# A change to a kernel

A Trainium2 kernel in raw Bass. Each change is traced through the code before it is run; then its result is given, and at the end why.

## The inputs

From the reference program:

~~~python
D_MODEL = 2048
BATCH = 1
SEQ = 256
DEPTH = 2
N_A = DEPTH // 2
N_B = DEPTH - N_A
SSM_WIDTH = D_MODEL
SSM_GROUP = 16
SSM_GROUPS = SSM_WIDTH // SSM_GROUP
SSM_STATE = 64
N_HEADS = 16
N_KV = 4
HPG = N_HEADS // N_KV
HEAD_DIM = D_MODEL // N_HEADS
ATT_WIDTH = N_HEADS * HEAD_DIM
N_BRANCH = 3
CMP_LEN = 32
CMP_STRIDE = 16
SEL_LEN = 64
SEL_TOPK = 16
WINDOW = 512
WIN_QBLOCK = 128
SEL_QCHUNK = 32
SEL_BONUS = 1e3
NEG = -1e30
EPS = 1e-6
DEPTH_2 = 1
GDN_HEADS = 8
GDN_HEAD_DIM = 128
GDN_WIDTH = GDN_HEADS * GDN_HEAD_DIM
GDN_CONV = 4
GDN_CHUNK = 64
MOBA_HEADS = 8
MOBA_HEAD_DIM = 128
MOBA_WIDTH = MOBA_HEADS * MOBA_HEAD_DIM
MOBA_BLOCK = 256
MOBA_TOPK = 3
MOBA_Q_CHUNK = 16
REL_BUCKETS = 32
REL_MAX_DIST = 2048
D_FF = ((8 * D_MODEL // 3 + 255) // 256) * 256
PROJ_SPLITS = (GDN_WIDTH,) * 4 + (GDN_HEADS,) * 2 + (MOBA_WIDTH,) * 3 + (D_MODEL,) * 2
D_PROJ = sum(PROJ_SPLITS)
RMS_EPS = 1e-6
NEG_INF = -1e30
_drawn_inputs = setup_inputs
def setup_inputs(seed=0):
    out = dict(first_inputs(seed))
    for name, value in second_inputs(seed + 1).items():
        if name != "x":
            out[name + "_2"] = value
    return out
def setup_inputs(seed=0):
    import zlib
    import numpy as np
    out = dict(_drawn_inputs(seed))
    spreads = {}
    factors = {'norm_g': 8.0,
     'mod_b': 8.0,
     'ssm_lam_re': 8.0,
     'ssm_b_glu': 8.0,
     'kv_norm_g': 8.0,
     'kv_mod_b': 8.0,
     'cmp_pe': 8.0,
     'cmp_b1': 8.0,
     'cmp_b2': 26.499,
     'q_norm_w_2': 6.084,
     'k_norm_w_2': 5.703}
    for name, (base, spread) in spreads.items():
        noise = np.random.default_rng([zlib.crc32(name.encode()), seed]).standard_normal(out[name].shape)
        drawn = base * np.exp(spread * noise) if base else spread * noise
        out[name] = __import__('jax').numpy.asarray(drawn.astype(out[name].dtype))
    for name, factor in factors.items():
        out[name] = (out[name] * factor).astype(out[name].dtype)
    return out
~~~

## The kernel

This version passes the check below. Parts that the changes do not touch are left out, as marked.

~~~python
import math
from contextlib import ExitStack
import numpy as np
import concourse.bass as bass
import concourse.mybir as mybir
F32 = mybir.dt.float32
ALU = mybir.AluOpType
ACT = mybir.ActivationFunctionType
AX_X = mybir.AxisListType.X
ds = bass.ds
P = 128
T = 256
# ... lines 13 to 56 left out
MIXED = ("u", "z", "glu", "out", "kv", "q")
# ... lines 58 to 60 left out
ROWS = ("mod0", "z")
# ... lines 62 to 76 left out
TURNS = {n: 4 * k for k, n in enumerate(m for m in MIXED if m not in ROWS)}
def build(nc, t):
    ctx = ExitStack()
    with ctx:
# ... lines 81 to 106 left out
        bank = [ctx.enter_context(nc.psum_tensor(f"bank{k}", [P, 512], F32)) for k in range(RING)]
        aux = ctx.enter_context(nc.psum_tensor("aux", [P, 2048], F32))
# ... lines 109 to 133 left out
        acc_ready = sem("acc_ready")
        acc_used = sem("acc_used")
# ... lines 136 to 232 left out
        def dense(pe, name, act, kd=KD, ready=None):
# ... lines 234 to 243 left out
            if name not in TURNS:
# ... lines 245 to 310 left out
        ACC = {n: (B(1, 0, 1024) if n == "q" else E[:, 0:1024] if n == "u" else E[:, 1024:2048])
               .rearrange("p (b x n) -> p b x n", b=2, x=2) for n in TURNS}
        MOD_BANK = {n: 2 + k % 2 for k, n in enumerate(TURNS)}
        MOD_AT = {n: T if n == "u" else 0 for n in TURNS}
        def mod_pair(dve, name, i, k):
            slots, acc = mod_slots(name, i, k), ACC[name]
            dve.wait_ge(acc_used, 2 * i + TURNS[name] + k + 1)
            for n, r in slots:
                wait_landed(dve, n, r)
            s0, s1 = (n % RING for n, _ in slots)
            for j in range(KD):
                at = slice(SLOT_COLS * j, SLOT_COLS * j + SLOT_COLS)
                w, a = ring[:, s0:s1 + 1:s1 - s0, at], acc[:, k % 2]
                if j == 0:
                    nc.vector.tensor_scalar(a, w, c_act[:, j:j + 1], None, ALU.mult)
                else:
                    nc.vector.scalar_tensor_tensor(a, w, c_act[:, j:j + 1], a, ALU.mult, ALU.add)
                if j < KD - 1:
                    dve.drain()
            dve.drain().then_inc(acc_ready, 1)
            for s in (s0, s1):
                nc.vector.nop().then_inc(slot_free[s], 1)
        def mod_columns(pe, name, i, k):
# ... lines 334 to 336 left out
            pe.wait_ge(acc_ready, 2 * i + TURNS[name] + k + 1)
# ... lines 338 to 341 left out
            last.then_inc(acc_used, 1)
        def dve_mods(dve, name):
            with dve.Fori(0, 2) as i:
                for k in range(2):
                    mod_pair(dve, name, i, k)
            dve_mod_bias(dve, name)
        def dve_mod_bias(dve, name):
            dve.wait_ge(acc_used, TURNS[name] + 6)
            at = 4 * PAIRS[name]
            nc.vector.tensor_tensor(mod[:, at:at + 16], A(MOD_BANK[name], MOD_AT[name], 16), col("mod_b", at, 16), ALU.add)
            dve.drain()
# ... lines 353 to 564 left out
        def dve_residual(dve, name, out, gate):
            def body(i, k):
                if name in TURNS and k % 2 == 0:
                    mod_pair(dve, name, i, k // 2)
# ... lines 569 to 581 left out
            if name in TURNS:
                dve_mod_bias(dve, name)
# ... lines 584 to 814 left out
        def pe_mod0(pe):
            pe.nop().then_inc(acc_used, 2)
# ... lines 817 to 907 left out
        bu_used = sem("bu_used")
# ... lines 909 to 1042 left out
            nc.scalar.activation(COS[b % 2], PH, ACT.Sin, scale=TURN / 2)
            act.drain()
            nc.scalar.activation(COS[b % 2], COS[b % 2], ACT.Square)
            act.drain()
            nc.scalar.activation(COS[b % 2], COS[b % 2], ACT.Copy, scale=-2.0, bias=1.0).then_inc(trig_ready, 1)
        def z_place(b):
            m = b // 2
            i, k = m // 4, m % 4
            n, r = place("z", i, k)
            return i, k, n, m, *row_place(m)
        z_rows = bank[1][:]
        def row_place(m):
            return BASE["z"] + 4 * (m % 4 // 2) + 1 + m % 2, 2 * (m // 4)
        def act_ssm(act):
            def finish(b):
                act.wait_ge(ysum_ready, b + 1)
                nc.scalar.activation(u_all[:, b, :], u_all[:, b, :], ACT.Gelu_apprx_tanh).then_inc(y_kept, 1)
            for b in range(SBLOCKS):
                if b + 1 < SBLOCKS:
                    act_trig(act, b + 1)
                if b:
                    finish(b - 1)
                if b % 2:
                    i, k, n, m, row, turn = z_place(b)
                    s = product_ready(act, "z", i, k)
                    nc.scalar.copy(z_all[:, 2 * m:2 * m + 2, :],
                                   bank[s][:].rearrange("p (f n) -> p f n", f=2)).then_inc(slot_free[s], 1)
                    act.wait_ge(rows_ready_m, MOD0 + m + 1)
                    act.wait_ge(cols_ready, MOD0 + m)
                    nc.scalar.copy(rstd[:], z_rows[:, 0:SLOT_COLS]).then_inc(slot_free[row % RING], 1)
            finish(SBLOCKS - 1)
            act.drain()
            nc.scalar.activation(B(1), B(1), ACT.Silu).then_inc(z_kept, 1)
        def pe_ssm(pe):
            def inputs(b):
                pe.wait_ge(bu_used, b + 1)
                for r in range(2):
                    for s in range(2):
                        for k in range(4):
                            rows = slice(32 * k, 32 * k + 32)
                            at = P * (2 * s + r)
                            last = nc.tensor.matmul(A(k, P * r, P), BT[rows, b, at:at + P], u_all[rows, b, P * s:P * s + P],
                                                    start=s == 0, stop=s == 1)
                last.then_inc(bu_ready, 1)
            def outputs(b):
                pe.wait_ge(turned, b + 1)
                pe.wait_ge(z_sined, b + 1)
                if b:
                    pe.wait_ge(ysum_ready, b)
                y = bank[2][:, 0:T]
                zc, zs = planes(ZC), planes(ZS)
                for k in range(4):
                    rows = slice(32 * k, 32 * k + 32)
                    nc.tensor.matmul(y[rows, 0:P], K0[rows, 32 * b:32 * b + 32], u_all[rows, b, 0:P], start=True, stop=False)
                for m, (c, z, r) in enumerate(((CA_RE, zc, 0), (CA_RE, zs, 1), (CA_IM, zs, 0), (CA_IM, zc, 1))):
                    for k in range(4):
                        rows, at = slice(32 * k, 32 * k + 32), 32 * (4 * b + k)
                        nc.tensor.matmul(y[rows, 1:P], c[:, at:at + 32], z[:, k, r, 0:P - 1], start=False, stop=m == 3)
                for m, (c, z, r) in enumerate(((C_RE, zc, 0), (C_RE, zs, 1), (C_IM, zs, 0), (C_IM, zc, 1))):
                    for k in range(4):
                        rows, at = slice(32 * k, 32 * k + 32), 32 * (4 * b + k)
                        last = nc.tensor.matmul(y[rows, P:2 * P], c[:, at:at + 32], z[:, k, r, :], start=m == 0, stop=m == 3)
                last.then_inc(y_ready, 1)
            pe.wait_ge(u_drained, 8)
            inputs(0)
            for b in range(SBLOCKS):
                if b:
                    outputs(b - 1)
                if b and b + 1 < SBLOCKS:
                    inputs(b + 1)
                i, k, n, m, row, turn = z_place(b)
                if b % 2 == 0:
                    slot_ready(pe, "z", i, k)
                dense_piece(n % RING, hT, KD * (b % 2), KD)
                if b % 2 == 0:
                    if m:
                        old, old_turn = row_place(m - 1)
                        wait_free(pe, old + RING, old_turn)
                        mod_row_columns(rstd[:], z_rows[:, 256 + 2 * m - 2:256 + 2 * m])
                    wait_landed(pe, row, turn)
                    wait_free(pe, row, turn)
                    mod_rows(row, z_rows[:, 0:SLOT_COLS])
                if b == 0:
                    mod_columns(pe, "u", 1, 1)
                    inputs(1)
            outputs(SBLOCKS - 1)
            wait_free(pe, row + RING, turn)
            mod_row_columns(rstd[:], z_rows[:, 256 + 14:256 + 16])
        def dve_turns(dve, b):
            dve.wait_ge(turns_ready, b + 1)
            nc.vector.tensor_scalar(ROUNDED, PH, ROUND, ROUND, ALU.add, ALU.subtract).then_inc(rounded, 1)
        def dve_ssm(dve):
            v = nc.vector
            def finish(b):
                dve.wait_ge(y_ready, b + 1)
                v.scalar_tensor_tensor(u_all[:, b, :], u_all[:, b, :], col("ssm_d", b, 1), bank[2][:, 0:T],
                                       ALU.mult, ALU.add).then_inc(ysum_ready, 1)
            dve_turns(dve, 1)
            for b in range(SBLOCKS):
                z, ms, zc = planes(Z[b % 2]), planes(MS), planes(ZC)
                w = aux[:].rearrange("p (k x n) -> p k x n", k=4, x=4)[:, :, 0:2, :]
                co, si = COS[b % 2], NSIN[b % 2]
# ... lines 1145 to 1150 stand in the diff
                v.tensor_tensor(z, w, both(co), ALU.mult).then_inc(bu_used, 1)
                dve.drain()
                v.tensor_tensor(z[:, :, 0, :], z[:, :, 0, :], ms[:, :, 1, :], ALU.subtract)
                v.tensor_tensor(z[:, :, 1, :], z[:, :, 1, :], ms[:, :, 0, :], ALU.add)
                dve.drain()
                for k in range(4):
                    m = mag2[:, 4 * b + k:4 * b + k + 1].to_broadcast([P, P])
                    for r in range(2):
                        v.tensor_tensor_scan(z[:, k, r, :], m, z[:, k, r, :], 0.0, ALU.mult, ALU.add)
                if b + 2 < SBLOCKS:
                    dve_turns(dve, b + 2)
                dve.drain()
                if b:
                    finish(b - 1)
                co3 = co.rearrange("p (k n) -> p k n", k=4)
                v.tensor_tensor(zc[:, :, 0, :], z[:, :, 0, :], co3, ALU.mult)
                v.scalar_tensor_tensor(zc[:, :, 1, :], z[:, :, 1, :], -1.0, co3, ALU.mult, ALU.mult)
                dve.drain().then_inc(turned, 1)
            finish(SBLOCKS - 1)
        def dve_z_bias(dve):
            dve.wait_ge(cols_ready, MOD0 + 8)
            at = 4 * PAIRS["z"]
            nc.vector.tensor_tensor(mod[:, at:at + 16], z_rows[:, 256:272], col("mod_b", at, 16), ALU.add)
            dve.drain()
        def pool_ssm(pool):
            g = nc.gpsimd
            def turns_of(b):
                if b:
                    pool.wait_ge(trig_ready, b)
                f = turns[:, 4 * b:4 * b + 4].rearrange("p (a o) -> p a o", o=1).to_broadcast([P, 4, P])
                even = cst("iota").rearrange("p (o c s) -> p o s c", o=1, s=2)[:, :, 0, :].to_broadcast([P, 4, P])
                g.tensor_tensor(PH.rearrange("p (k n) -> p k n", k=4), f, even, ALU.mult)
                pool.drain().then_inc(turns_ready, 1)
                pool.wait_ge(rounded, b + 1)
                g.tensor_tensor(PH, PH, ROUNDED, ALU.subtract).then_inc(frac_ready, 1)
            pool.wait_ge(angle_ready, 1)
            pool.wait_ge(x_in, 32)
            pool.wait_ge(h_ready, 4)
            for b in range(2):
                turns_of(b)
            for b in range(SBLOCKS):
                if b + 2 < SBLOCKS:
                    turns_of(b + 2)
                pool.wait_ge(turned, b + 1)
                if b:
                    pool.wait_ge(y_ready, b)
                g.tensor_tensor(planes(ZS), planes(Z[b % 2]), both(NSIN[b % 2]), ALU.mult)
                pool.drain().then_inc(z_sined, 1)
        def act_glu(act):
            s_all = tiles(B(2))
            def body(i, k):
                s = product_ready(act, "glu", i, k)
                for f in range(2):
                    at = 2 * k + f
                    o = COL["b_glu"][0] + at
                    last = nc.scalar.activation(s_all[:, ds(8 * i + at, 1), :].rearrange("p a n -> p (a n)"),
                                                bank[s][:, T * f:T * f + T], ACT.Sigmoid,
                                                bias=cols[:, ds(8 * i + o, 1)])
                last.then_inc(slot_free[s], 1)
            steps(act, "glu", body)
        def dve_glu(dve):
            for s in range(DENSE["glu"]):
                if s % 2 == 0:
                    mod_pair(dve, "glu", s // 4, s // 2 % 2)
                if s == 0:
                    dve_z_bias(dve)
                    dve.wait_ge(yz_ready, 1)
                n, r = place("glu", s // 4, s % 4)
                dve.wait_ge(slot_free[n % RING], r + n // RING + 2)
                nc.vector.tensor_tensor(B(2, 512 * s, 512), B(2, 512 * s, 512), B(1, 512 * s, 512),
                                        ALU.mult).then_inc(glu_ready, 1)
            dve_mod_bias(dve, "glu")
        def pool_glu(pool):
            pool.wait_ge(y_kept, SBLOCKS)
            pool.wait_ge(z_kept, 1)
            nc.gpsimd.tensor_tensor(B(1), B(1), B(0), ALU.mult).then_inc(yz_ready, 1)
        KC, VC, KS, KW = (B(4, 1024 * k, 1024) for k in range(4))
        v_row = E[:].rearrange("p (b t n) -> p b t n", b=2, t=TT)
        cmp_in = [[B(5, 2048 * k + 1024 * h, 1024) for h in range(2)] for k in range(2)]
        q_all = tiles(B(0))
        zn = arena[:, 4096:4 * 4096].rearrange("p (j n) -> p j n", n=T)
        hid = W[:, 0:120].rearrange("p (k n) -> p k n", k=2)
        kcT = W[:, 128:188]
        vcr = W[0:NCMP, 256:768]
        gates = small[:, 0:96].rearrange("p (t n) -> p t n", t=TT)
        qg = B(5, 0, 1024).rearrange("p (h n) -> p h n", h=4)
        vg = W[:, 1024:1536].rearrange("p (b t n) -> p b t n", b=2, t=TT)
        vcg = W[0:NCMP, 1536:1664]
        SS, PP, PT = B(5, 1024, 1024), B(5, 2048, 1024), B(5, 3072, 1024)
        mx, rc = small[:, 96:100], small[:, 100:104]
        cmp_ready = sem("cmp_ready")
        hid_act = sem("hid_act")
        cmp_out = sem("cmp_out")
        kc_kept = sem("kc_kept")
        vc_kept = sem("vc_kept")
        gates_ready = sem("gates_ready")
        gates_summed = sem("gates_summed")
        gates_raw = sem("gates_raw")
        folds_ready = sem("folds_ready")
        gate_fold, gate_rows = W[:, 1920:1984], W[:, 1664:1920]
        beta_fold, beta_rows = W[:, 1536:1568], W[:, 1280:1536]
        gates_kept = sem("gates_kept")
        group_staged = sem("group_staged")
        s_ready = sem("s_ready")
        s_shifted = sem("s_shifted")
        e_ready = sem("e_ready")
        p_ready = sem("p_ready")
        pT_ready = sem("pT_ready")
        pT_kept = sem("pT_kept")
        o_ready = sem("o_ready")
        o_used = sem("o_used")
        att_ready = sem("att_ready")
        def dve_norm1(dve):
            dve_rstd(dve, 1)
            dve_modulated(dve, tiles(B(0)), col("kv_norm_g"), KSC, KSH)
            dve_mods(dve, "kv")
            dve_modulated(dve, hT[:], col("norm_g", 16, 16), SC1, SH1)
        def act_kv(act):
            drain_to(act, "kv", tiles(B(4)))
            def body(i, k):
                s = product_ready(act, "kvrow", i, k)
                nc.scalar.copy(v_row[:, k // 2, :, SLOT_COLS * (k % 2):SLOT_COLS * (k % 2) + SLOT_COLS],
                               bank[s][:].rearrange("p (t n) -> p t n", t=TT)).then_inc(slot_free[s], 1)
            steps(act, "kvrow", body)
        def dve_cmp_in(dve):
            wait_drained(dve, "kv")
            for k, src in ((0, KC), (1, VC)):
# ... lines 1278 to 2560 left out
            pe.wait_ge(mix_ready, 1)
            pe_late_residual(pe, "out2", tiles(B(0)), o_halves, OUT2_H)
            pe_ffn(pe)
        @block.scalar
        def _(act):
            act_start(act)
            act_ssm_params(act)
            act_mean_square(act, B(2))
            act_mod0(act)
            act_u(act, 0)
            act_trig(act, 0)
            act_u(act, 4)
            act_ssm(act)
            act_glu(act)
            act_residual(act, "out", tiles(B(3)), 1)
            act_kv(act)
            act_cmp(act)
            drain_to(act, "q", q_all, ACT.Copy, SCALE)
            act_gates_raw(act)
            act_zc(act)
            act_attend(act)
            act_late_residual(act, "o", tiles(B(2)), 2)
            act_final0(act)
            for s in range(LCOUNT["gdn"]):
                act_raw(act, s)
                if s == AHEAD - 1:
                    act_beta_raw(act)
                if s == AHEAD:
                    act_beta(act)
                    act_conv(act, 0)
                if s == 3:
                    act_beta_cum(act)
                    act_beta_wide(act, 0)
                if s == 4:
                    act_beta_wide(act, 1)
                    act_beta_exps(act)
                    act_conv(act, 1)
                    act_decay(act)
                if s == 5:
                    act_qk_roots(act, 0)
                    act_qk_roots(act, 1)
                if s == 6:
                    act_conv(act, 2)
                if s == 7:
                    act_qk_roots(act, 2)
                    act_conv(act, 3)
                if s == 8:
                    act_qk_roots(act, 3)
            act_conv(act, 4)
            act_conv(act, 5)
            for s in range(LCOUNT["za"]):
                late_drain(act, "za", s, two_tiles(za, s), ACT.Silu)
            act_qkb(act)
            act_scan(act)
            act_norms(act)
            for s in range(1, LCOUNT["gb"]):
                late_keep(act, "gb", s)
                late_act(act, "gb", s - 1, two_tiles(gb_all, s - 1), ACT.Sigmoid)
            late_act(act, "gb", 3, two_tiles(gb_all, 3), ACT.Sigmoid)
            act_moba(act)
            act_mix(act)
            act_late_residual(act, "out2", tiles(B(2)), 3)
            act_ffn(act)
        @block.gpsimd
        def _(pool):
            pool_ssm(pool)
            pool_glu(pool)
            pool_squares(pool, "out")
            pool_attend(pool)
            pool_squares(pool, "o")
            pool_squares(pool, "out2")
        @block.vector
        def _(dve):
            dve_start(dve)
            dve_ssm_params(dve)
            dve.wait_ge(c_ready, 1)
            dve_ssm_matrices(dve)
            for step in range(3, STEPS):
                dve_norm0(dve, step)
            nc.vector.nop().then_inc(h_ready, 4)
# ... lines 2641 to 2647 stand in the diff
            dve_residual(dve, "out", tiles(B(3)), GT0)
            dve_norm1(dve)
            dve_cmp_in(dve)
            dve_cmp(dve)
            dve_mods(dve, "q")
            dve_zc(dve)
            dve_attend(dve)
            nc.vector.tensor_tensor(gain[:], col("final_g"), col("mix_g"), ALU.mult)
            dve_late_residual(dve, "o", tiles(B(1)), o_halves, tiles(B(2)), GT1, gain)
            dve_final0(dve)
            dve_fold_beta(dve)
            dve_conv(dve, 0)
            dve_beta(dve)
            dve_conv(dve, 1)
            dve_beta_sums(dve)
            dve_decay(dve)
            dve_conv(dve, 2)
            dve_qk(dve, 0)
            dve_qk(dve, 1)
            dve_conv(dve, 3)
            dve_qk(dve, 2)
            dve_qk(dve, 3)
            dve_heads(dve)
            dve_conv(dve, 4)
            dve_conv(dve, 5)
            dve_solve(dve)
            dve_scan(dve)
            dve_norms(dve)
            dve_qkb(dve)
            dve_moba(dve)
            dve_mix(dve)
            dve_late_residual(dve, "out2", tiles(B(0)), o_halves, tiles(B(2)), None, col("ffn_g"))
            dve_ffn(dve)
def constants():
    i = np.arange(P)
    con = {
        "ident": np.eye(P),
        "causal": np.concatenate([np.zeros((P, P)), np.where(i[None, :] <= i[:, None], 0, NEG)], 1),
        "cum": (i[:, None] // CH == i[None, :] // CH) & (i[:, None] <= i[None, :]),
        "same": i[:, None] // CH == i[None, :] // CH,
        "decay_neg": np.where((i[:, None] // CH == i[None, :] // CH) & (i[:, None] <= i[None, :]), 0, NEG),
        "strict": i[:, None] % CH < np.arange(CH)[None, :],
    }
    tok = np.arange(TT)[None, :, None] * P + i[:, None, None]
    seen = (np.arange(NCMP) * CMP_STRIDE + CMP_LEN - 1)[None, None, :] <= tok
    con["cmp_neg"] = np.where(seen, 0, NEG).reshape(P, -1)
    con["cmp_one"] = seen.reshape(P, -1)
    flips = np.concatenate([con["ident"][::-1], con["causal"][::-1, P:]], 1).astype(np.float32)
    con["iota"] = np.broadcast_to(np.arange(T), (P, T))
    con = np.concatenate([np.asarray(con[n], np.float32) for n, _ in CONSTS], 1)
    eye = np.zeros((P, 16, CH), np.float32)
    for p in range(P):
        for c in range(16):
            eye[p, c, 16 * (p % 4) + c] = 1
    dist = np.maximum(T - 1 - np.arange(512), 0)
    d = dist.astype(np.float32)
    ratio = np.log(np.maximum(d, np.float32(16)) / np.float32(16)) / np.float32(math.log(2048 / 16))
    large = np.minimum(16 + (ratio * np.float32(16)).astype(np.int32), 31)
    bucket = np.where(dist < 16, dist, large)
    onehot = (np.arange(32)[:, None] == bucket[None, :]).astype(np.float32)
    return np.ascontiguousarray(con), eye, onehot, flips
def ring_tiles(x, w_qg, w_in, kv):
    def cut(w):
        return w.reshape(-1, P, w.shape[1] // SLOT_COLS, SLOT_COLS).transpose(2, 1, 0, 3).reshape(w.shape[1] // SLOT_COLS, P, -1)
    def part(w, first, name):
        return cut(w[:, first:first + SLOT_COLS * (COUNT | LCOUNT)[name]])
    z_first = D + 48
    zs = cut(w_qg[:, z_first + D:z_first + 3 * D])
    return {
        "mod": cut(np.concatenate([x["mod_w"][0], x["kv_mod_w"], x["mod_w"][1]], 1)),
        "uk": x["ssm_w_in"][0][:, 0:D // 2].reshape(STEPS, 2, P, D // 2).transpose(0, 2, 1, 3).reshape(STEPS, P, -1),
        "u": cut(x["ssm_w_in"][0][:, D // 2:D]), "z": cut(x["ssm_w_in"][0][:, D:2 * D]),
        "glu": cut(x["ssm_w_glu"][0]), "out": cut(x["ssm_w_out"][0]),
        "kv": cut(kv[:, 0:D]), "kvrow": part(kv, D, "kvrow"),
        "cmp": x["cmp_w1"].reshape(2, CMP_LEN, P, P).transpose(0, 2, 1, 3).reshape(2, P, -1),
        "q": cut(w_qg[:, 0:D]), "zc": part(w_qg, z_first, "zc"),
        "zs": zs.reshape(2, 4, 2, P, SLOT).swapaxes(0, 1).reshape(16, P, SLOT),
        "o": cut(x["nsa_w_o"][0]), "gdn": part(w_in, 0, "gdn"), "za": part(w_in, 3072, "za"),
        "qb": part(w_in, 4112, "qb"), "kb": part(w_in, 4112 + D // 2, "kb"), "vb": part(w_in, 6160, "vb"),
        "ga": part(w_in, 7184, "ga"), "gb": part(w_in, 9232, "gb"), "gb2": part(w_in, 9232 + D // 2, "gb2"),
# ... lines 2728 to 2787 left out
~~~

## The check

Each version is built for the chip and then run in the instruction-level simulator with its race detector on. The run must end, and the outputs must be finite and agree with the reference within bounds. A version can fail by a data race, a semaphore race, a deadlock, NaN or inf, wrong values, a read of memory that it has not written, or a refusal by the build. The simulator fills memory that was never written with NaN and refuses most reads of bytes that still belong to an earlier tile.

## Change 1, to the kernel above

~~~diff
--- before.py
+++ after.py
@@ -1145,6 +1145,8 @@
                 dve.wait_ge(trig_ready, b + 1)
                 dve.wait_ge(bu_ready, b + 1)
                 dve.wait_ge(frac_ready, min(b + 2, SBLOCKS))
+                if b == 1:
+                    dve_mod_bias(dve, "u")
                 v.tensor_tensor(ms, w, both(si), ALU.mult)
                 if b > 1:
                     dve.wait_ge(z_sined, b - 1)
@@ -2641,7 +2643,8 @@
             dve_k0(dve)
             nc.vector.nop().then_inc(bu_used, 1)
             dve_turns(dve, 0)
-            dve_mods(dve, "u")
+            for p in range(4):
+                mod_pair(dve, "u", p // 2, p % 2)
             dve_ssm(dve)
             dve_glu(dve)
             dve.wait_ge(x_again, 32)
~~~

### Trace

1. The diff, hunk by hunk.
   - Hunk 1, in `dve_ssm`: at `b == 1`, after the waits on `trig_ready`, `bu_ready` and `frac_ready`, it adds `dve_mod_bias(dve, "u")`. This waits on `acc_used`, reads `A(MOD_BANK["u"], MOD_AT["u"], 16)` and writes 16 columns of `mod`.
   - Hunk 2, in the vector block: `dve_mods(dve, "u")`, a `Fori` over `i` plus the bias, becomes four unrolled `mod_pair` calls. These touch `acc_used`, `acc_ready`, `slot_free` and `ACC["u"] = E[:, 0:1024]`.

2. Do the unrolled calls keep the same indices? `p // 2, p % 2` gives (0,0), (0,1), (1,0), (1,1), the order of the old loop. `TURNS["u"]` is 0, since `u` is the first mixed name not in `ROWS`. The waits on `acc_used` are 1, 2, 3, 4. `pe_mod0` starts it at 2, and each `mod_columns` adds 1. `acc_ready` still reaches 4. `i` is now a Python int; `dve_glu` already calls `mod_pair` that way with `s // 4`. The count closes.

3. Which wait left the front of `dve_ssm`? The old bias did `dve.wait_ge(acc_used, TURNS[name] + 6)`, that is 6: the initial 2 plus four `mod_columns`. It therefore held DVE until the fourth, `mod_columns(pe, "u", 1, 1)`, had finished. The last `mod_pair` only needs 4, which is two `mod_columns`. DVE now enters trip `b = 0` with `mod_columns` (1,0) and (1,1) possibly outstanding.

4. Can the new place of the wait hang? PE at `b == 0` runs `inputs(0)`, the dense piece, `mod_rows`, `mod_columns(pe, "u", 1, 1)`, then `inputs(1)`. `inputs(1)` waits for `bu_used` 2, which is the nop plus DVE's trip 0. Trip 0 needs `bu_ready` 1, from `inputs(0)`. Trip 1 needs `bu_ready` 2, after `mod_columns` (1,1) on PE, so `acc_used` 6 follows. No cycle appears.

5. Is the bias value still intact at `b == 1`? `MOD_BANK["u"]` is 2 and `MOD_AT["u"]` is 256, so it reads columns 256 to 271 of bank 2 of `aux`. `inputs(b)` writes `A(k, P * r, P)`, columns 0 to 255 of banks 0 to 3. A `start` there clears written bits, not data, as the Trainium skill's PSUM page states. The columns survive `inputs(1)`, and `inputs(2)` waits for `bu_used` 3, which comes after the bias. The read is of sound data and meets no PE write to `aux`.

6. What does trip 0 read while PE may run `mod_columns`? `w = aux[:].rearrange("p (k x n) -> p k x n", k=4, x=4)[:, :, 0:2, :]` covers columns 0 to 255 of all four banks, bank 2 among them. `v.tensor_tensor(ms, w, both(si), ALU.mult)` and `v.tensor_tensor(z, w, both(co), ALU.mult)` both read it. The waits in front are `trig_ready` 1, `bu_ready` 1 and `frac_ready` 2.

7. Does any of those come after `mod_columns` (1,1)? `bu_ready` 1 is incremented by the last matmul of `inputs(0)`, earlier on PE. `trig_ready` 1 comes from `act_trig(act, 0)`, before `act_ssm`. `frac_ready` 2 comes from Pool's `turns_of(1)`, which needs `trig_ready` 1 and `rounded` 2, the latter from `dve_turns(dve, 1)`. None passes through PE's `b == 0` step after `inputs(0)`.

8. Is there an order the other way? `mod_columns` (1,1) waits for `acc_ready` 4, incremented by the last `mod_pair` just before `dve_ssm`. Nothing makes it wait for `bu_used` 2; only `inputs(1)`, issued after it, does. The body lines 338 to 341 are left out, but the bias reads bank 2 under `acc_used`, so its matmuls write there.

9. Does the disjoint column range save it? The PSUM page says TensorE writing and VectorE reading one bank and quadrant collide even at different columns, and the read returns wrong data. The DVE read spans 128 partitions, so every quadrant is shared. The removed wait was the only printed order between the two. Later trips are clear: the last `u` columns precede `inputs(1)`, hence `bu_ready` 2.

10. Does trip 0 also overwrite `E[:, 0:1024]`, read by `mod_columns`? The places of `MS`, `Z` and `ZC` are left out, so this stays undecided.

11. Weighing: counts, deadlock and the late bias hold. The unordered pair is PE's `mod_columns(pe, "u", 1, 1)` writing `aux` bank 2 against DVE's trip 0 reading that bank. The forecast is a data race in the form of a PSUM bank conflict; some doubt remains over whether the accesses are flagged at disjoint columns.

Verdict before the run: it fails with a data race (chance of passing: 24 in 100).

### Result

The version failed with a data race.

~~~text
PsumBankConflict: PSUM bank conflict (core 0): PE WRITE(aux) and the earlier DVE READ(aux) both use PSUM bank 6, partitions 0-31, and nothing orders them: the earlier instruction is DVE instruction #172 and engine PE is only synchronized with DVE instructions through #169.
Prior Instruction I-13794 : DVE TensorTensor out=[dt.float32@xT_set:[[4096, 128], [1, 1024]]] in=[dt.float32@aux_set:[[2048, 128], [512, 4], [1, 256]], dt.float32@W_set+512:[[2048, 128], [128, 4], [0, 2], [1, 128]]] op=AluOpType.mult  update:S[bu_used]++1
Current Instruction I-1859 :  PE Matmult wait:S[acc_ready]>=4 out=[dt.float32@aux_set+1292:[[2048, 128], [1, 1]]] in=[dt.float32@ones_set:[[128, 128], [1, 1]], dt.float32@E_set+512:[[2048, 128], [1, 128]]] start_tensor_calc=True stop_tensor_calc=True tile_size=(128, 128) tile_position=(0, 0) 
~~~

## Why change 1 failed

Another version passed the same check. Against the failing version:

~~~diff
--- before.py
+++ after.py
@@ -1123,6 +1123,7 @@
                     wait_free(pe, row, turn)
                     mod_rows(row, z_rows[:, 0:SLOT_COLS])
                 if b == 0:
+                    pe.wait_ge(bu_used, 2)
                     mod_columns(pe, "u", 1, 1)
                     inputs(1)
             outputs(SBLOCKS - 1)
@@ -1194,6 +1195,8 @@
                 if b + 2 < SBLOCKS:
                     turns_of(b + 2)
                 pool.wait_ge(turned, b + 1)
+                if b == 0:
+                    pool.wait_ge(acc_used, TURNS["u"] + 6)
                 if b:
                     pool.wait_ge(y_ready, b)
                 g.tensor_tensor(planes(ZS), planes(Z[b % 2]), both(NSIN[b % 2]), ALU.mult)
~~~

`dve_mods(dve, "u")` ended in the bias, whose `dve.wait_ge(acc_used, TURNS[name] + 6)` held DVE until all four `u` `mod_columns` were done. Moving the bias to `b == 1` leaves trip 0 without that wait. Its remaining `bu_ready` 1 comes from `inputs(0)`, which PE issues before `mod_columns(pe, "u", 1, 1)`.

The message names the pair. DVE's `v.tensor_tensor(z, w, both(co), ALU.mult)`, the one with `update:S[bu_used]++1`, reads columns 0 to 255 of all four `aux` banks. PE's matmul waits only for `acc_ready>=4` and writes `aux_set+1292`, which is 1024 + 268: `aux` bank 2, PSUM bank 6. PE is known to follow DVE only through #169; the read is #172.

The deciding rule is the PSUM page's: two engines must be ordered per bank and quadrant, even at disjoint columns. So a chip would be harmed too whenever the two overlap in time, with `PSUM_COLLISION` and mostly wrong read data (not run).

`pe.wait_ge(bu_used, 2)` cures this: the initial nop plus trip 0's multiply make 2. `inputs(1)` needs that value anyway, and trip 0 no longer waits for the fourth `mod_columns`, so no cycle arises. The added Pool wait on `acc_used` 6 restores another lost order, likely `ZS` against the accumulator in `E`; that placement is not printed.

The trace in hindsight. The forecast was right. Steps 6 to 9 decided it, with the pair, bank and missing order that the message reports. 

Step 8 inferred the bank 2 write from the bias because the body of `mod_columns` is left out; `aux_set+1292` confirms it. The result also settles step 11's doubt: disjoint columns are flagged.

Step 10 stayed open on left-out places. The message puts trip 0's `Z` in `xT`, not `E`. The step omitted Pool's `ZS`, whose first write is also no longer ordered after the fourth `mod_columns`; the passing version adds `pool.wait_ge(acc_used, TURNS["u"] + 6)` there. That second race is likely, but no run shows it.

To carry over. When a wait moves later on a queue, list every instruction it used to hold back, on that engine and on engines that follow it, and check each against what the awaited instructions read and write, two engines' accesses to PSUM by bank and quadrant rather than by columns.
